# A change to a kernel

A Trainium2 kernel in Tile. Each change is traced through the code before it is run; then its result is given, and at the end why.

## The inputs

From the reference program:

~~~python
D_MODEL = 1024
BATCH = 1
SEQ = 512
DEPTH = 2
HEAD_DIM = 64
CONV_CH = D_MODEL // 4
CONV_WIDTH = 31
ATT_WIDTH = 3 * D_MODEL // 8
N_ATT_HEADS = ATT_WIDTH // HEAD_DIM
DILATION_PAIRS = ((128, 1), (512, 4), (2048, 16))
ATT_BLOCK = 128
ALIBI_MAX_EXP = 8.0
MASK_VALUE = -1e30
REC_WIDTH = 3 * D_MODEL // 8
REC_KEY_DIM = 64
REC_VAL_DIM = 64
N_REC_HEADS = REC_WIDTH // REC_VAL_DIM
REC_KEY_WIDTH = N_REC_HEADS * REC_KEY_DIM
REC_CHUNK = 64
F_TINY = 1e-30
MIX_WIDTH = CONV_CH + ATT_WIDTH + REC_WIDTH
IN_SPLITS = (CONV_CH, CONV_CH, ATT_WIDTH, ATT_WIDTH, ATT_WIDTH,
             REC_KEY_WIDTH, REC_KEY_WIDTH, REC_KEY_WIDTH, REC_WIDTH, REC_WIDTH)
IN_COLS = sum(IN_SPLITS)
D_FF = ((8 * D_MODEL // 3 + 127) // 128) * 128
FFN_CONV_WIDTH = 3
N_MOD = 6
EPS = 1e-6
kernel_name = "hybrid_conv_dilattn_hgrn2_encoder"
_drawn_inputs = setup_inputs
def setup_inputs(seed: int = 0) -> dict:
    key = jax.random.key(seed)
    ks = jax.random.split(key, 18)
    f32 = jnp.float32
    D = D_MODEL
    def nrm(k, shape, scale):
        return jax.random.normal(k, shape, f32) * scale
    return {
        "x": nrm(ks[0], (BATCH, SEQ, D), 1.0),
        "c": nrm(ks[1], (BATCH, D), 1.0),
        "w_ada": nrm(ks[2], (DEPTH, D, N_MOD * D), 0.5 * D ** -0.5),
        "b_ada": nrm(ks[3], (DEPTH, N_MOD * D), 0.02),
        "norm1_w": 1.0 + nrm(ks[4], (DEPTH, D), 0.05),
        "w_in": nrm(ks[5], (DEPTH, D, IN_COLS), D ** -0.5),
        "conv_a_w": nrm(ks[6], (DEPTH, CONV_WIDTH, CONV_CH), CONV_WIDTH ** -0.5),
        "conv_a_b": nrm(ks[7], (DEPTH, CONV_CH), 0.02),
        "ln_a_w": 1.0 + nrm(ks[8], (DEPTH, CONV_CH), 0.05),
        "ln_a_b": nrm(ks[9], (DEPTH, CONV_CH), 0.02),
        "lb_gamma": nrm(ks[10], (DEPTH, 2, REC_KEY_WIDTH), 1.0),
        "rec_norm_w": 1.0 + nrm(ks[11], (DEPTH, REC_WIDTH), 0.05),
        "w_out": nrm(ks[12], (DEPTH, MIX_WIDTH, D), MIX_WIDTH ** -0.5),
        "norm2_w": 1.0 + nrm(ks[13], (DEPTH, D), 0.05),
        "w_up": nrm(ks[14], (DEPTH, D, 2 * D_FF), D ** -0.5),
        "conv_f_w": nrm(ks[15], (DEPTH, FFN_CONV_WIDTH, 2 * D_FF), FFN_CONV_WIDTH ** -0.5),
        "w_down": nrm(ks[16], (DEPTH, D_FF, D), D_FF ** -0.5),
        "final_norm_w": 1.0 + nrm(ks[17], (D,), 0.05),
    }
def setup_inputs(seed=0):
    import zlib
    import numpy as np
    out = dict(_drawn_inputs(seed))
    spreads = {}
    factors = {'norm1_w': 3.777,
     'conv_a_b': 8.0,
     'ln_a_w': 21.875,
     'ln_a_b': 49.546,
     'lb_gamma': 4.865,
     'rec_norm_w': 6.388,
     'norm2_w': 8.0}
    for name, (base, spread) in spreads.items():
        noise = np.random.default_rng([zlib.crc32(name.encode()), seed]).standard_normal(out[name].shape)
        drawn = base * np.exp(spread * noise) if base else spread * noise
        out[name] = __import__('jax').numpy.asarray(drawn.astype(out[name].dtype))
    for name, factor in factors.items():
        out[name] = (out[name] * factor).astype(out[name].dtype)
    return out
~~~

## The kernel

This version passes the check below. Parts that the changes do not touch are left out, as marked.

~~~python
from contextlib import ExitStack
import numpy as np
import concourse.bass as bass
import concourse.tile as tile
from concourse import mybir
from concourse.masks import make_identity
F32 = mybir.dt.float32
F32R = mybir.dt.float32r
U8 = mybir.dt.uint8
AF = mybir.ActivationFunctionType
ALU = mybir.AluOpType
AX = mybir.AxisListType
PSUM = bass.MemoryType.PSUM
L = 2
D = 1024
T = 512
KD = D // 128
NIN = 28
NFF = 22
NH = 6
EPS = 1e-6
TINY = 1e-30
CW = 31
BW = 896
A_VAL, A_GATE, Q_ATT, K_ATT, V_ATT, Q_REC, Z_F, Z_B, I_REC, G_REC = 0, 2, 4, 7, 10, 13, 16, 19, 22, 25
FIRST = [I_REC, A_GATE, Z_F, Z_B, Q_REC, G_REC]
REST = [A_VAL, A_GATE + 1, A_VAL + 1, Q_ATT, K_ATT, V_ATT,
        Z_F + 1, Z_B + 1, Q_REC + 1, I_REC + 1, G_REC + 1, Q_ATT + 1, K_ATT + 1, V_ATT + 1,
        I_REC + 2, G_REC + 2, Q_REC + 2, Z_F + 2, Z_B + 2, Q_ATT + 2, K_ATT + 2, V_ATT + 2]
UPFIRST = 3
GROUPS = [(0, 5), (5, 10), (10, 14), (14, 18), (18, 22)]
OUT1, OUT2 = [5, 2, 6, 3], [0, 1, 4, 7]
H2 = T // 2
BUFFERS = dict(wr=(4, 3), wh=(4, 4), wl=(4, 4), hx=(4, 8), qk=(4, 3), PT=(4, 4), KK=(4, 1), QQ=(4, 1), S=(4, 1),
               TT=(6, 1), ao=(2, 2), vr=(2, 2), va=(2, 1), bias=(4, 2), wa=(4, 1), tmp=(2, 5), P=(2, 2), sc=(1, 1),
               ap=(4.25, 1), acc=(2, 2), sm=(0.03125, 8), km=(2, 1), gs=(2, 3), qr=(2, 2), t2=(2, 2))
ORDER = ["wh", "wl", "wa", "bias", "wr", "tmp", "km", "P", "ap", "acc", "gs", "qr", "vr", "va", "ao", "t2", "sc",
         "hx", "PT", "TT", "qk", "KK", "QQ", "S", "sm"]
MTAG = ["qk", "PT", "KK", "QQ", "S", "TT"]
P_N1, P_BADA, P_CW, P_CB, P_LW, P_LB, P_RW, P_N2, P_FW = 0, 8, 56, 118, 120, 122, 124, 127, 135
P_LAYER = P_FW + 3 * 2 * NFF
P_FINAL = L * P_LAYER
P_GAM = P_FINAL + 8
NPAR = P_GAM + 2 * L * 3
def mix(ap, off, dims):
    return bass.AP(tensor=ap.tensor, offset=ap.offset + off, ap=[ap.ap[0]] + [list(d) for d in dims])
def size(ap):
    n = 1
    for d in ap.shape[1:]:
        n *= d
    return n
def span(ap):
    lo = hi = ap.offset % ap.ap[0][0]
    for s, n in ap.ap[1:]:
        if s > 0:
            hi += s * (n - 1)
        else:
            lo += s * (n - 1)
    return lo, hi
SLACK = 0.5
LAG = 5
ADAF = 0.2
WAR = 0.1
CM = 1.0
CP = 2.5
FINE = 1
WA = 5
SM = 0.2
HK = 8
L0 = 1
BP = 0.5
WM = 4
ADAG = 0.0
ADAH = 0.0
ADAI = 0.0
EV = 0.5
RP = 1.0
AP = 2.0
DM = 1.0
ADAP = 1.0
ADAM = 2.0
BIAS = 0.8
NPE = 5
ADA_ORDER = list(range(16, 24)) + [x for k in range(8) for x in (32 + k, 24 + k)]
ADA_PE = [t for i, t in enumerate(ADA_ORDER) if (i + 1) * NPE // 24 > i * NPE // 24]
class Clock:
    SETS = {AF.Exp: "exp", AF.Sigmoid: "sig", AF.Sqrt: "sqrt", AF.Gelu: "gelu"}
    def __init__(self):
        self.t = dict(PE=0.0, DVE=0.0, ACT=0.0, POOL=0.0)
        self.w = {}
        self.last = {}
        self.avail = {}
        self.psum = set()
        self.set = None
    @staticmethod
    def hop(a, b):
        if a == "PE":
            return 0.0 if b == "PE" else 0.2
        return 0.0 if a == "DMA" else 0.33 if b == "PE" else 0.13
    def written(self, ap, eng=None):
        lo, hi = span(ap)
        return max((t + self.hop(e, eng) for a, b, t, e in self.w.get(ap.tensor.name, ())
                    if a <= hi and lo <= b), default=None)
# ... lines 104 to 119 left out
        ps = any(a.tensor.name in self.psum for a in ins + [out])
# ... lines 121 to 136 left out
    def __init__(self, clock, real, name):
        self.clock, self.real, self.name = clock, real, name
    def __getattr__(self, op):
        f = getattr(self.real, op)
        def call(*a, **k):
            r = f(*a, **k)
            out = k["out"] if "out" in k else a[0]
            aps = [v for v in list(a) + list(k.values()) if isinstance(v, bass.AP)]
            outs = [out] + ([k["accum_out"]] if "accum_out" in k else [])
            ins = [v for v in aps if all(v is not o for o in outs)]
            func = k.get("func", next((v for v in a if isinstance(v, type(AF.Exp))), None))
            self.clock.issue(self.name, self.clock.cost(self.name, op, out, ins, k, func), outs, ins)
            return r
        return call
class Kernel:
    def __init__(self, ctx, tc, a):
        self.tc, self.nc, self.a = tc, tc.nc, a
        nc = self.nc
        self.clk = Clock()
# ... lines 156 to 159 left out
        def pool(name, bufs, **kw):
            return ctx.enter_context(tc.tile_pool(name=name, bufs=bufs, **kw))
        self.one = pool("one", 1)
        self.ps = pool("ps", 1, space=PSUM)
        self.free_slots, self.slot, self.count = {}, {}, 0
        for tag, (kb, n) in BUFFERS.items():
# ... lines 166 to 172 left out
    def place(self):
        for tag in ORDER:
            for o in self.free_slots[tag]:
                self.one.tile([128, o["size"]], F32, tag=o["name"], name=o["name"] + "_0")
    def sb(self, shape, tag, dt=F32):
        q = [o for t in ([tag] if isinstance(tag, str) else tag) for o in self.free_slots[t]]
        o = min(q, key=lambda x: x["last"])
        self.free_slots[o["tag"]].remove(o)
        self.count += 1
        t = o["pool"].tile([128, o["size"]], dt, tag=o["name"], name=f"{o['name']}_{self.count}")
        name = t.tensor.name
        self.slot[name] = o
        if o["pool"] is self.ps:
            self.clk.psum.add(name)
        self.clk.avail[name] = o["last"] + WAR
        n = 1
        for d in shape[1:]:
            n *= d
        v = t[:, :n]
        if len(shape) == 3:
            v = v.rearrange("p (a b) -> p a b", b=shape[2])
        elif len(shape) == 4:
            v = v.rearrange("p (a b c) -> p a b c", b=shape[2], c=shape[3])
        return v
    def pst(self, tag, shape=(128, 512)):
        return self.sb(list(shape), tag)
    def give(self, *tiles):
        for t in tiles:
            o = self.slot.pop(t.tensor.name)
            o["last"] = max(o["last"], self.clk.last.get(t.tensor.name, 0.0))
            self.free_slots[o["tag"]].append(o)
    def room(self, tags, n=1):
        q = [x for tag in ([tags] if isinstance(tags, str) else tags) for x in self.free_slots[tag]]
        if len(q) < n:
            return None
        return sorted(x["last"] for x in q)[n - 1]
    def dma(self, out, in_, eng=None):
        (eng or self.nc.sync).dma_start(out=out, in_=in_)
        c = self.clk
        sb = out if in_.tensor.name in self.a_names else in_
        t = max(c.t.get("DMA", 0.0), c.t["PE"], c.written(sb) or 0.0, c.avail.get(sb.tensor.name, 0.0)) + size(sb) * sb.shape[0] * 4 / 350e3
        c.t["DMA"] = t
        if sb is out:
            lo, hi = span(out)
            c.w.setdefault(out.tensor.name, []).append((lo, hi, t + (4.5 if eng is self.nc.gpsimd else 2.4), "DMA"))
        c.last[sb.tensor.name] = t + 2.0
    def shift(self, out, in_):
        self.nc.sync.dma_start(out=out.bitcast(F32), in_=in_.bitcast(F32))
        c = self.clk
        t = max(c.t.get("DMA", 0.0), c.t["PE"], c.written(in_) or 0.0) + size(in_) * in_.shape[0] * 4 / 350e3
        c.t["DMA"] = t
        lo, hi = span(out)
        c.w.setdefault(out.tensor.name, []).append((lo, hi, t + 2.4, "DMA"))
        c.last[out.tensor.name] = t + 2.4
    def mm(self, out, lhsT, rhs, start, stop, **kw):
        self.nc.tensor.matmul(out, lhsT=lhsT, rhs=rhs, start=start, stop=stop, **kw)
        n, m = size(out), out.shape[0]
        c = 0.009 + n * 0.000408 if rhs.dtype == F32R else n * 0.00168 * {32: 0.5, 64: 0.51}.get(m, 1.0)
        self.clk.issue("PE", c, [out], [lhsT, rhs])
    def transpose(self, out, in_):
        self.nc.tensor.transpose(out, in_, self.ident)
        self.clk.issue("PE", 0.109, [out], [in_])
    def spawn(self, gen, prio, slack=0.0):
        th = dict(gen=gen, prio=prio, need=(), slack=slack)
        self.threads.append(th)
        self.threads.sort(key=lambda x: x["prio"])
        return th
# ... lines 240 to 263 left out
    def advance(self, th):
        try:
            th["need"] = next(th["gen"])
        except StopIteration:
            th["over"] = True
            self.threads.remove(th)
    def run_threads(self):
        now = 0.0
        while self.threads:
            now = max(now, self.clk.t["PE"])
            best = None
            for th in self.threads:
                r = self.ready(th)
                if r is None:
                    continue
                if r <= now + 0.05:
                    best = (r, th)
                    break
                if best is None or r < best[0]:
                    best = (r, th)
            assert best, "every thread waits"
            now = max(now, best[0])
            self.advance(best[1])
    def queue_chunks(self, chunks, wide):
        self.chunks, self.wide, self.cur_chunk = chunks, wide, 0
        self.raw, self.wt, self.loaded = {}, {}, set()
    def load_chunk(self, i):
        t = self.sb([128, 1024], "wr")
        src = self.chunks[i]
        self.dma(t[:, :src.shape[1]], src)
        self.raw[i] = t[:, :src.shape[1]]
    def loader(self):
        for i in range(len(self.chunks)):
            if i not in self.loaded:
                yield ("wr",)
                self.loaded.add(i)
                self.load_chunk(i)
    def splitter(self):
        for i in range(len(self.chunks)):
            more = MTAG + ["bias", "wa", "ap"] if i in self.wide else []
            yield (lambda: 0.0 if i in self.raw and i <= self.cur_chunk + (WA if i in self.wide else 3) else None,)
            t = self.raw.pop(i)
            yield (t, [["wh"] + more, 1], [["wl"] + more, 1])
            hi = self.sb([128, 1024], ["wh"] + more, F32R)[:, :t.shape[1]]
            self.copy(hi, t)
            yield (hi, DM, [["wl"] + more, 1])
            lo = self.sb([128, 1024], ["wl"] + more, F32R)[:, :t.shape[1]]
            self.v.tensor_tensor(out=lo, in0=t, in1=hi.bitcast(F32), op=ALU.subtract)
            self.give(t)
            self.wt[i] = (hi, lo)
    def next_chunks(self, n=1):
        i = self.cur_chunk
        self.cur_chunk += n
        yield (lambda: 0.0 if all(j in self.wt for j in range(i, i + n)) else None,)
        return [self.wt.pop(j) for j in range(i, i + n)]
    def faster(self, out, in_, act, dve):
        c = self.clk
        w = c.written(in_) or 0.0
        ps = in_.tensor.name in c.psum
        n = size(in_)
        ta = max(c.t["ACT"], w) + 0.000833 * n + (0.05 if ps else 0.093)
        td = max(c.t["DVE"], w) + (0.00104 if ps else 0.00053) * n + 0.07
        (act if ta <= td + BIAS else dve)()
    def scaled(self, out, in_, scale):
        self.faster(out, in_, lambda: self.s.activation(out, in_, AF.Copy, scale=scale),
                    lambda: self.v.tensor_scalar(out, in_, scale, None, ALU.mult))
    def shifted(self, out, in_, bias):
        self.faster(out, in_, lambda: self.s.activation(out, in_, AF.Identity, bias=bias),
                    lambda: self.v.tensor_scalar(out, in_, bias, None, ALU.add))
    def copy(self, out, in_):
        self.faster(out, in_, lambda: self.s.copy(out, in_), lambda: self.v.tensor_copy(out, in_))
    def block(self, ps, w, c0, act, first, last, start=None):
        wh, wl = w
        ah, al = act
        s = slice(c0, c0 + 128)
        wide = size(ps) > H2
# ... lines 340 to 347 left out
    def split_act(self, src, tile2):
        self.copy(tile2[:, 0], src)
        self.v.tensor_tensor(out=tile2[:, 1], in0=src, in1=tile2[:, 0].bitcast(F32), op=ALU.subtract)
    def setup(self):
        nc, one = self.nc, self.one
        def const(name, shape, value):
            t = one.tile(shape, F32, name=name)
            nc.gpsimd.memset(t, value)
            return t
        self.x = [one.tile([128, T], F32, name=f"x{k}") for k in range(KD)]
        self.par = one.tile([128, NPAR], F32, name="par")
        self.cb = one.tile([128, D], F32, name="cb")
        self.msk = one.tile([128, 5, 128], U8, name="msk")
        self.eps = const("eps", [128, 1], EPS)
        self.onesD = const("onesD", [128, 128], 1.0 / D)
        self.mean32 = const("mean32", [128, 1], 1.0 / 32)
        self.onesC = const("onesC", [128, 128], 1.0 / 256)
        self.ident = one.tile([128, 128], F32, name="ident")
        make_identity(nc, self.ident)
        self.dummy = one.tile([128, 1], F32, name="dummy")
        self.st = [const(f"st{d}", [128, 3, 128], 0.0) for d in range(2)]
        self.mod = [one.tile([128, 48], F32, name=f"mod{l}") for l in range(L)]
        self.amul = [one.tile([128, 16], F32, name=f"amul{l}") for l in range(L)]
        self.cT = one.tile([128, 2, KD], F32, name="cT")
        self.lb = one.tile([128, 3, 2, 6], F32, name="lb")
    def bounds(self):
        g = self.par[:, P_GAM:P_GAM + 12].rearrange("p (l j) -> p l j", l=2)
        yield (self.par, lambda: self.clk.written(self.h[KD - 1]))
        lw = self.one.tile([128, 3, 6], F32, name="lw")
        v = self.v
        v.tensor_tensor(out=lw[:, 0], in0=g[:, 0], in1=g[:, 1], op=ALU.max)
        for l in range(2):
            v.tensor_tensor(out=lw[:, 1 + l], in0=g[:, l], in1=lw[:, 0], op=ALU.subtract)
        yield (lw[:, 1:3],)
        self.s.activation(lw[:, 1:3], lw[:, 1:3], AF.Exp)
        yield (lw[:, 1:3],)
        v.tensor_tensor(out=lw[:, 0], in0=lw[:, 1], in1=lw[:, 2], op=ALU.add)
        v.reciprocal(lw[:, 0], lw[:, 0])
        for l in range(2):
            v.tensor_tensor(out=lw[:, 1 + l], in0=lw[:, 1 + l], in1=lw[:, 0], op=ALU.mult)
        v.tensor_tensor(out=lw[:, 2], in0=lw[:, 1], in1=lw[:, 2], op=ALU.add)
        for l in range(2):
            v.tensor_tensor(out=self.lb[:, 0, l], in0=lw[:, 1 + l], in1=lw[:, 1], op=ALU.subtract)
        v.tensor_scalar(self.lb[:, 1], self.lb[:, 0], -1.0, 1.0, ALU.mult, ALU.add)
        v.tensor_scalar(self.lb[:, 2], self.lb[:, 0], -1.0, TINY, ALU.mult, ALU.add)
    def masks(self):
        yield ("PT", lambda: self.clk.written(self.h[KD - 1]))
        t = self.sb([128, 5, 128], "PT")
        self.dma(t, self.a["masks"])
        yield (t,)
        self.copy(self.msk, t)
        self.give(t)
    def pcol(self, l, off, i=0):
        c = l * P_LAYER + off + i
        return self.par[:, c:c + 1]
    def ada_load(self, l, t, tag, eng=None):
        w = self.sb([128, D], tag)
        if l == 0 and t in ADA_PE:
            self.dma(w, self.a["w_sh0"][KD + ADA_PE.index(t)].rearrange("p k c -> p (k c)"), eng)
        else:
            self.dma(w, self.a["w_ada"][l, t], eng)
        return w
    def ada_tile(self, l, t, w):
        self.v.tensor_tensor_reduce(out=w, in0=w, in1=self.cb, scale=1.0, scalar=self.pcol(l, P_BADA, t),
                                    op0=ALU.mult, op1=ALU.add, accum_out=self.mod[l][:, t:t + 1])
        self.ada_mul(l, t)
        self.give(w)
    def ada_pe(self, l, t, w):
        w = w.rearrange("p (k c) -> p k c", c=128)
        ps = self.pst("m")
# ... lines 418 to 422 left out
        u = self.sb([128, 128], "tmp")
# ... lines 424 to 432 left out
    def ada_mul(self, l, t):
        k = t % 8
        if t // 8 in (1, 4):
            j = 0 if t // 8 == 1 else 8
            nw = self.pcol(l, P_N1 if j == 0 else P_N2, k)
            self.v.scalar_tensor_tensor(self.amul[l][:, j + k:j + k + 1], self.mod[l][:, t:t + 1], 1.0, nw,
                                        ALU.add, ALU.mult)
# ... lines 440 to 455 left out
    def sq_acc(self, k, acc, s):
        if k == 0:
            self.s.activation(acc[:, s], self.x[k][:, s], AF.Square)
            return ()
        sq = self.sb([128, T], "tmp")
        self.s.activation(sq[:, s], self.x[k][:, s], AF.Square)
        return (sq,)
    def sq_add(self, sq, acc, s):
        for t in sq:
            self.v.tensor_tensor(out=acc[:, s], in0=acc[:, s], in1=t[:, s], op=ALU.add)
            self.give(t)
    def preload(self, func):
        self.s.activation(self.dummy, self.eps, func)
    def rstd(self, sums, s):
        yield tuple(t[:, s] for t in sums) + ("m2", "tmp", "sm")
        ps = self.pst("m2", [128, 2, 512])
        self.mean_sq(ps[:, 0], sums, s, True, True)
        d = yield from self.roots(ps[:, 0], s)
        yield from self.spread(ps[:, 1], d)
        self.give(d)
        yield (ps[:, 1, :s.stop - s.start],)
        return ps
    def mean_sq(self, ps, sums, s, first, last):
        n = (s.stop - s.start) // 128
        for j, t in enumerate(sums):
            for i in range(n):
                c = s.start + 128 * i
                self.mm(ps[:, i:i + 1], t[:, c:c + 128], self.onesD[:, :1], first and i + j == 0,
                        last and i == n - 1 and j == len(sums) - 1)
    def roots(self, ps, s):
        n = (s.stop - s.start) // 128
        m = self.sb([128, n], "sm")
        yield (ps[:, :n],)
        self.s.activation(m, ps[:, :n], AF.Sqrt, bias=self.eps)
        yield (m,)
        self.v.reciprocal(m, m)
        d = self.sb([128, n, 128], "tmp")
        for i in range(n):
            self.v.tensor_scalar(d[:, i], self.ident, m[:, i:i + 1], float(D), ALU.mult, ALU.mult)
        self.give(m)
        return d
    def spread(self, ps, d):
        for i in range(0, d.shape[1], 2):
            yield (d[:, i:i + 2],)
            self.mm(ps[:, 128 * i:128 * i + 256], self.onesD, d[:, i:i + 2].rearrange("p i t -> p (i t)"), True, True)
    def modulate(self, l, which, k, r, h2, s):
        base = 24 * which
        sh = self.mod[l][:, base + k:base + k + 1]
        am = self.amul[l][:, 8 * which + k:8 * which + k + 1]
        u = self.sb([128, T], "tmp")
        self.v.scalar_tensor_tensor(u[:, s], self.x[k][:, s], am, r, ALU.mult, ALU.mult)
        self.s.activation(h2[:, 0, s], u[:, s], AF.Identity, bias=sh)
        yield
        self.v.scalar_tensor_tensor(h2[:, 1, s], u[:, s], sh, h2[:, 0, s].bitcast(F32), ALU.add, ALU.subtract)
        self.give(u)
        yield
    def out_thread(self, k, r, s):
        o = self.x[k]
        self.v.scalar_tensor_tensor(o[:, s], o[:, s], self.par[:, P_FINAL + k:P_FINAL + k + 1], r,
                                    ALU.mult, ALU.mult)
        self.dma(self.a["out"][:, k, s], o[:, s])
# ... lines 517 to 562 left out
                self.h.append(self.sb([128, 2, T], "hx", F32R))
# ... lines 564 to 603 left out
    def tile_gemm(self, acts, done=()):
        w, = yield from self.next_chunks()
        yield ([self.gtags],)
        ps = self.pst(self.gtags)
        for k, act in enumerate(acts):
            yield (w[0], w[1], act[0], act[1])
            yield from self.block(ps, w, k * 128, act, k == 0, k == len(acts) - 1)
            if done:
                self.give(done[k])
        self.give(*w)
        return ps
    def residual(self, l, off, n, ps, s=slice(0, T)):
        g = self.mod[l][:, off + n:off + n + 1]
        self.v.scalar_tensor_tensor(self.x[n][:, s], ps[:, s], g, self.x[n][:, s], ALU.mult, ALU.add)
        self.give(ps)
    def start(self):
# ... lines 620 to 622 left out
        self.sc, self.sh = {}, {}
        def load_ada(k):
            self.sc[k] = self.ada_load(0, 8 + k, tags)
            self.sh[k] = self.sb([128, KD, 128], tags)
            self.dma(self.sh[k], a["w_sh0"][k])
# ... lines 628 to 636 left out
        self.h = [self.sb([128, 2, T], "hx", F32R) for _ in range(KD)]
        crep = self.sb([128, KD, 32], "sc")
        self.s.activation(self.cT[:, 1], self.cT[:, 0], AF.Sigmoid)
        v.tensor_tensor(out=self.cT[:, 0], in0=self.cT[:, 0], in1=self.cT[:, 1], op=ALU.mult)
        diag = self.sb([128, KD, 128], "TT")
# ... lines 642 to 645 left out
        v.tensor_copy(crep, self.cT[:, 0].unsqueeze(2).to_broadcast([128, KD, 32]))
        def more():
            for k in range(3, KD):
                yield ([tags, 2],)
                load_ada(k)
# ... lines 651 to 656 left out
                sq = self.sb([128, T], "tmp")
# ... lines 658 to 684 left out
        def scales():
            for k in range(KD):
                yield (lambda: 0.0 if k in self.sc else None,)
                yield (self.sc[k], self.cb, SM)
                self.ada_tile(0, 8 + k, self.sc.pop(k))
# ... lines 690 to 710 left out
        def mods():
            for k in range(KD):
                for s in (halves if k < HK else [slice(0, T)]):
                    yield (self.amul[0][:, k:k + 1], self.mod[0][:, k:k + 1], acc[:, s], "tmp", DM)
                    m = self.modulate(0, 0, k, acc[:, s], self.h[k], s)
                    next(m)
                    yield (self.h[k][:, 0, s],)
                    next(m)
            self.give(acc)
# ... lines 720 to 734 left out
        for n, ps in zip(FIRST, pss):
# ... lines 736 to 752 left out
        yield from self.last_group(l, 16, [self.mixed[k] for k in OUT2], (l, 1))
    def finish_mixed(self, k, src):
        yield (lambda: 0.0 if self.open else None,)
        yield ("hx", src)
        t = self.sb([128, 2, T], "hx", F32R)
        self.copy(t[:, 0], src)
        yield (t[:, 0], DM)
        self.v.tensor_tensor(out=t[:, 1], in0=src, in1=t[:, 0].bitcast(F32), op=ALU.subtract)
        self.give(src)
        self.mixed[k] = (t[:, 0], t[:, 1])
    def evac(self, l, n, ps):
        cur, v, sc = self.cur, self.v, self.s
# ... lines 765 to 776 left out
            t = self.sb([128, T], "tmp")
# ... lines 778 to 780 left out
        elif n >= Z_F:
            d, p = (0, n - Z_F) if n < Z_B else (1, n - Z_B)
            yield (ps, "tmp") + (("KK", "TT") if d == 0 else (lambda: 0.0 if ("KK", p) in cur else None,))
            s = self.sb([128, T], "tmp")
            if d == 0:
                cur["KK", p] = self.sb([128, 2, T], "KK")
                cur["TT", p] = self.sb([128, 3, T], "TT")
            KK, TT = cur["KK", p], cur["TT", p]
# ... lines 789 to 797 left out
            if d == 0:
                self.shifted(TT[:, 2], s, lb)
            self.give(s)
            yield (KK[:, d], DM)
            self.scaled(KK[:, d], KK[:, d], oml)
            if d:
                cur["zb", p] = True
        elif n >= V_ATT:
            p = n - V_ATT
            yield (ps, "tmp")
            t = self.sb([128, T], "tmp")
            self.copy(t, ps)
            self.give(ps)
            cur["Va", p] = self.spawn(self.to_tokens(t, "va"), 0, SLACK)
            yield (lambda: 0.0 if ("qa", p) in cur and ("ka", p) in cur else None,)
            self.spawn(self.att(l, p), AP, SLACK)
        elif n >= Q_ATT:
            q = n < K_ATT
            p = n - Q_ATT if q else n - K_ATT
            own = [slice(0, 64), slice(64, 128)]
            if q:
                yield (ps, "qk")
                t = self.sb([128, 2, T], "qk", F32R)
                for hd in range(2):
                    sc.activation(t[own[hd], hd], ps[own[hd]], AF.Copy, scale=-0.125)
                for hd in range(2):
                    yield (t[:, hd], DM)
                    v.scalar_tensor_tensor(t[own[1 - hd], hd], ps[own[hd]], -0.125, t[own[hd], hd].bitcast(F32),
                                           ALU.mult, ALU.subtract)
            else:
                yield (ps, ["qk", 2])
                t = [self.sb([128, 2, T], "qk", F32R) for _ in range(2)]
                for hd in range(2):
                    self.copy(t[hd][own[hd], 0], ps[own[hd]])
                for hd in range(2):
                    yield (t[hd][:, 0], DM)
                    v.tensor_tensor(out=t[hd][own[hd], 1], in0=ps[own[hd]], in1=t[hd][own[hd], 0].bitcast(F32),
                                    op=ALU.subtract)
            self.give(ps)
            if not q:
                for hd in range(2):
                    yield (t[hd],)
                    self.shift(t[hd][own[1 - hd]], t[hd][own[hd]])
            cur["qa" if q else "ka", p] = t
        elif n >= A_GATE:
            yield (ps, "acc")
            s = self.sb([128, T], "acc")
            sc.activation(s, ps, AF.Sigmoid)
            self.give(ps)
            cur["ag", n - A_GATE] = s
        else:
            if n == 0:
# ... lines 850 to 852 left out
                self.gp.memset(cur["apad"][:, :, T + CW // 2:], 0.0)
            yield (ps, lambda: 0.0 if ("ag", n) in cur and "apad" in cur else None)
            yield (cur["ag", n], DM)
            v.tensor_tensor(out=cur["apad"][:, n, CW // 2:CW // 2 + T], in0=ps, in1=cur["ag", n], op=ALU.mult)
            self.give(ps)
            self.th["conv", n] = self.spawn(self.conv(l, n), CP, SLACK)
        for p in range(3):
            if ("rec", p) not in self.th and all((k, p) in cur for k in ("gs", "V", "zb", "q")):
                self.th["rec", p] = self.spawn(self.rec(l, p), RP, SLACK)
    def to_tokens(self, t, tag):
        yield (t, "m", tag)
        pt = self.pst("m", [128, 4, 128])
        for c in range(4):
            self.transpose(pt[:, c], t[:, c * 128:(c + 1) * 128])
        self.give(t)
        o = self.sb([128, 4, 128], tag)
        self.cur[tag] = o
        yield (pt,)
        self.copy(o, pt)
        self.give(pt)
    def conv(self, l, n):
# ... lines 874 to 896 left out
        sq = [self.sb([128, T], "tmp") for _ in range(2)]
# ... lines 898 to 910 left out
        for i in range(2):
            yield (0.3, "tmp")
            lw, lb = self.pcol(l, P_LW, i), self.pcol(l, P_LB, i)
            v.tensor_tensor(out=acc[i], in0=acc[i], in1=r, op=ALU.mult)
            v.tensor_scalar(acc[i], acc[i], lw, lb, ALU.mult, ALU.add)
            s = self.sb([128, T], "tmp")
            self.s.activation(s, acc[i], AF.Sigmoid)
# ... lines 918 to 921 left out
    def rec(self, l, p):
        cur = self.cur
        v, mm = self.v, self.mm
        KK, TT, q = cur.pop(("KK", p)), cur.pop(("TT", p)), cur.pop(("q", p))
        yield (cur.pop(("V", p)), "QQ", "km", "S", "sc")
        V = cur["vr"]
        QQ = self.sb([128, 2, T], "QQ")
        kd = self.sb([128, T], "km")
        v.tensor_tensor(out=kd, in0=KK[:, 0], in1=KK[:, 1], op=ALU.add)
        for d in range(2):
            v.tensor_tensor(out=QQ[:, d], in0=q, in1=TT[:, 1 - d], op=ALU.mult)
        S = self.sb([128, 2, 4, 128], "S")
        sc = self.sb([128, 2, 4, 32], "sc")
        def scores(lhs, rhs, w):
            ps = self.pst("m2", [128, 2, 512])
            for c in range(4):
                for hd in range(2):
                    for j in range(4):
                        mm(ps[32 * j:32 * j + 32, hd, c * w:(c + 1) * w], lhs(hd, c * 128 + 32 * j),
                           rhs(hd, c * 128 + 32 * j), True, True, tile_position=(64 * hd, 32 * j))
            return ps[:, :, :4 * w].rearrange("p h (c w) -> p h c w", c=4)
        hp = lambda t, hd: t[64 * hd:64 * hd + 64]
        yield (kd, q, "m2")
        ps = scores(lambda hd, s: hp(kd, hd)[:, s:s + 32], lambda hd, s: hp(q, hd)[:, s:s + 32], 32)
        self.give(kd, q)
        h = 1
        diag = True
        for lev in range(7):
            n = T // (2 * h)
# ... lines 951 to 1003 left out
        for d in range(2):
            cs = range(3) if d == 0 else range(1, 4)
            yield (KK, "m", "tmp")
            kt_ps = self.pst("m", [128, 4, 128])
            for c in cs:
                self.transpose(kt_ps[:, c], KK[:, d, c * 128:(c + 1) * 128])
            kt = self.sb([128, 4, 128], "tmp")
            self.copy(kt[:, cs[0]:cs[-1] + 1], kt_ps[:, cs[0]:cs[-1] + 1])
            self.give(kt_ps)
            kts.append(kt)
        self.give(KK)
        for d in range(2):
            cs = range(3) if d == 0 else range(1, 4)
            kt = kts[d]
            yield (kt, "m")
            u = self.pst("m", [128, 4, 128])
            for c in cs:
                mm(u[:, c], kt[:, c], V[:, c], True, True)
            self.give(kt)
            yield (u,)
            st = self.st[d]
            seq = list(cs) if d == 0 else list(cs)[::-1]
            for i, c in enumerate(seq):
                for hd in range(2):
                    r = slice(64 * hd, 64 * hd + 64)
                    if i == 0:
                        v.tensor_copy(st[r, i, r], u[r, c, r])
                    else:
                        v.scalar_tensor_tensor(st[r, i, r], st[r, i - 1, r], TT[r, d, 128 * c:128 * c + 1], u[r, c, r],
                                               ALU.mult, ALU.add)
            self.give(u)
        self.give(TT)
        yield (self.st[0], self.st[1], S, "m")
        o = self.pst("m", [128, 4, 128])
        for c in range(4):
            for hd in range(2):
                mm(o[:, c, 64 * hd:64 * hd + 64], S[:, hd, c], V[:, c, 64 * hd:64 * hd + 64],
                   c == 0 and hd == 0, False)
            last = [x for x in ((1, c - 1) if c > 0 else None, (0, 2 - c) if c < 3 else None) if x]
            for i, (qi, si) in enumerate(last):
                mm(o[:, c], QQ[:, qi, c * 128:(c + 1) * 128], self.st[1 - qi][:, si],
                   False, c == 3 and i == len(last) - 1)
        self.give(S, QQ, V)
        yield (o, ["tmp", 2], "sm")
        sq = self.sb([128, 8, 64], "tmp")
# ... lines 1049 to 1051 left out
        on = self.sb([128, 8, 64], "tmp")
# ... lines 1053 to 1070 left out
    def att(self, l, p):
# ... lines 1072 to 1075 left out
        for hd in range(2):
            self.dma(bias[hd], self.a["bias"][2 * p + hd])
        PT = [self.sb([128, 2, T], "PT") for _ in range(4)]
        ths = []
        for hd in range(2):
# ... lines 1081 to 1085 left out
        V = cur["va"]
        yield tuple(PT) + (V, "m")
        o = self.pst("m")
        for kt in range(4):
# ... lines 1090 to 1102 left out
    def att_tile(self, q, k, b, PT, hd, qt):
        v, mm = self.v, self.mm
# ... lines 1105 to 1110 left out
        P = self.sb([128, T], "P")
# ... lines 1112 to 1117 left out
        self.s.activation(P, P, AF.Exp, scale=-1.0, bias=mn, accum_out=z)
# ... lines 1119 to 1124 left out
        for kt in range(4):
# ... lines 1126 to 1131 left out
    def ffn(self, l):
        self.gtags = ["g", "m", "m2"]
        if l + 1 < L:
            self.ada2 = self.spawn(self.ada_thread(l, range(40, 48), ["bias", "wa"], ADAF, ADAH), 4)
            order = [x for k in range(8) for x in (8 + k, k)] + list(range(16, 24)) \
                + [x for k in range(8) for x in (32 + k, 24 + k)] + list(range(40, 48))
            self.ada = self.spawn(self.ada_thread(l + 1, order, ["bias", "wa"], ADAF, ADAG), 5)
        self.m, self.gate = {}, {}
        pss = yield from self.first_group(2 * UPFIRST)
        acts = [(h[:, 0], h[:, 1]) for h in self.h]
        for j in range(UPFIRST):
            for i in range(2):
                self.spawn(self.ffn_col(l, j, i, pss[2 * j + i]), 3 if j == 0 else 4)
        for gi, (j0, j1) in enumerate(GROUPS):
            for j in range(j0, j1):
                if j >= UPFIRST:
                    for i in range(2):
                        self.spawn(self.ffn_col(l, j, i, (yield from self.tile_gemm(acts))), 3)
                if j == j0 and 0 < gi < len(GROUPS) - 1:
                    yield from self.down(l, gi - 1)
        self.give(*self.h)
        yield from self.down(l, len(GROUPS) - 2)
        if l + 1 < L:
            yield (self.ada,)
        j0, j1 = GROUPS[-1]
        yield (lambda: 0.0 if all(j in self.m for j in range(j0, j1)) else None,)
        yield from self.last_group(l, 40, [self.m[j] for j in range(j0, j1)], (l + 1, 0) if l + 1 < L else None)
    def down(self, l, gi):
        yield (self.ada2,)
        j0, j1 = GROUPS[gi]
        yield (lambda: 0.0 if all(j in self.m for j in range(j0, j1)) else None,)
        for n in range(KD):
            ps = yield from self.tile_gemm([self.m[j] for j in range(j0, j1)])
            self.residual(l, 40, n, ps)
        self.give(*[self.m[j][0] for j in range(j0, j1)])
    def ffn_col(self, l, j, i, ps):
# ... lines 1168 to 1170 left out
        t = self.sb([128, T], "tmp")
        self.s.activation(t, ps, AF.Copy, scale=w[1])
# ... lines 1173 to 1183 left out
        g = self.gate.pop(j)
        yield (g, t, [MTAG, 1], DM)
        v.tensor_tensor(out=t, in0=g, in1=t, op=ALU.mult)
        self.give(g)
        m = self.sb([128, 2, T], MTAG, F32R)
        yield (t,)
        self.copy(m[:, 0], t)
        yield (m[:, 0], DM)
        v.tensor_tensor(out=m[:, 1], in0=t, in1=m[:, 0].bitcast(F32), op=ALU.subtract)
        self.give(t)
        self.m[j] = (m[:, 0], m[:, 1])
    def main(self):
        for l in range(L):
            yield from self.mixers(l)
            yield from self.ffn(l)
    def run(self):
        a = self.a
        ch, wide = [], set()
        for l in range(L):
            wide |= set(range(len(ch), len(ch) + KD))
            ch += [a["w_in0"][l, k] for k in range(KD)] + [a["w_in"][l, n] for n in range(len(REST))]
            ch += [a["w_out1"][l, n] for n in range(KD)] + [a["w_out2"][l, k] for k in range(len(OUT2))]
            wide |= set(range(len(ch) - len(OUT2), len(ch) + KD))
            ch += [a["w_up0"][l, k] for k in range(KD)]
            up = lambda j: [a["w_up"][l, 2 * (j - UPFIRST) + i] for i in range(2)]
            dn = lambda gi: [a["w_down1"][l, n, :, GROUPS[gi][0] * 128:GROUPS[gi][1] * 128] for n in range(KD)]
            for gi, (j0, j1) in enumerate(GROUPS):
                for j in range(j0, j1):
                    if j >= UPFIRST:
                        ch += up(j)
                    if j == j0 and 0 < gi < len(GROUPS) - 1:
                        ch += dn(gi - 1)
            ch += dn(len(GROUPS) - 2) + [a["w_down2"][l, k] for k in range(GROUPS[-1][1] - GROUPS[-1][0])]
            wide |= set(range(len(ch) - GROUPS[-1][1] + GROUPS[-1][0], len(ch)))
        self.queue_chunks(ch, wide)
        with self.tc.manual_schedule():
            self.setup()
            self.spawn(self.main(), 9)
            self.run_threads()
def layout(x, c, w_ada, b_ada, norm1_w, w_in, conv_a_w, conv_a_b, ln_a_w, ln_a_b, lb_gamma, rec_norm_w,
           w_out, norm2_w, w_up, conv_f_w, w_down, final_norm_w):
    g = {k: np.asarray(v) for k, v in locals().items()}
    out = {}
    out["xT"] = g["x"][0].T.reshape(KD, 128, T).transpose(1, 0, 2)
    out["c"] = g["c"].reshape(1, D)
    out["cT"] = g["c"].reshape(KD, 128).T
    out["w_sh0"] = g["w_ada"][0].reshape(KD, 128, 48, 128).transpose(2, 1, 0, 3)[[*range(KD), *ADA_PE]]
    out["w_ada"] = g["w_ada"].transpose(0, 2, 1).reshape(L, 48, 128, D)
    def tiles(w):
        l, k, n = w.shape
        return w.reshape(l, k // 128, 128, n // 128, 128).transpose(0, 3, 2, 1, 4).reshape(l, n // 128, 128, k)
    wi = g["w_in"].reshape(L, KD, 128, NIN, 128)
    out["w_in0"] = wi[:, :, :, FIRST].reshape(L, KD, 128, len(FIRST) * 128)
    out["w_in"] = tiles(g["w_in"])[:, REST]
    wo = g["w_out"].reshape(L, KD, 128, D)
    out["w_out1"] = tiles(wo[:, OUT1].reshape(L, len(OUT1) * 128, D))
    out["w_out2"] = wo[:, OUT2]
    pairs = [t for j in range(NFF) for t in (j, NFF + j)]
    wu = g["w_up"].reshape(L, KD, 128, 2 * NFF, 128)
    out["w_up0"] = wu[:, :, :, pairs[:2 * UPFIRST]].reshape(L, KD, 128, 2 * UPFIRST * 128)
    out["w_up"] = tiles(g["w_up"])[:, pairs[2 * UPFIRST:]]
    j0 = GROUPS[-1][0]
    out["w_down1"] = tiles(g["w_down"][:, :j0 * 128])
    out["w_down2"] = g["w_down"][:, j0 * 128:].reshape(L, NFF - j0, 128, D)
    def cols(v):
        return v.reshape(-1, 128).T
    par = []
    for l in range(L):
        par += [cols(g["norm1_w"][l]), cols(g["b_ada"][l])]
        par += [g["conv_a_w"][l].reshape(CW, 2, 128).transpose(2, 1, 0).reshape(128, 2 * CW)]
        par += [cols(g[k][l]) for k in ("conv_a_b", "ln_a_w", "ln_a_b", "rec_norm_w", "norm2_w")]
        par += [g["conv_f_w"][l].reshape(3, 2 * NFF, 128).transpose(2, 1, 0).reshape(128, 6 * NFF)]
    par += [cols(g["final_norm_w"]), cols(g["lb_gamma"])]
    out["par"] = np.concatenate(par, axis=1)
    assert out["par"].shape[1] == NPAR
    s, t = np.arange(128)[:, None] % 32, np.arange(128)[None, :] % 32
    out["masks"] = np.stack([(s // (2 * h) == t // (2 * h)) & (s // h != t // h) for h in (1, 2, 4, 8, 16)],
                            1).astype(np.float32)
    d = np.abs(np.arange(BW)[None, :] - 384 - np.arange(128)[:, None])
    m = (d <= 64).astype(np.float64) + ((d % 4 == 0) & (d <= 256)) + (d % 16 == 0)
    slope = 2.0 ** (-8.0 * np.arange(1, NH + 1) / NH)
    out["bias"] = np.where(m > 0, slope[:, None, None].astype(np.float32) * d - np.log(np.maximum(m, 1)),
                           1e30).astype(np.float32)
    return {k: np.ascontiguousarray(v) for k, v in out.items()}
def build(tc, aps):
    with ExitStack() as ctx:
        Kernel(ctx, tc, aps).run()
def kernel(**inputs):
    import concourse.bacc as bacc
    from concourse.bass_utils import run_bass_kernel_spmd
    arrays = layout(**inputs)
    nc = bacc.Bacc("TRN2", target_bir_lowering=False, num_devices=1, dynamic_dma_scratch_size=1024)
    aps = {k: nc.dram_tensor(k, v.shape, mybir.dt.from_np(v.dtype), kind="ExternalInput").ap()
           for k, v in arrays.items()}
    aps["out"] = nc.dram_tensor("out", (128, KD, T), F32, kind="ExternalOutput").ap()
    with tile.TileContext(nc) as tc:
        build(tc, aps)
    r = run_bass_kernel_spmd(nc, [arrays], core_ids=[0])
    y = r.results[0]["out"]
    return np.ascontiguousarray(y.transpose(1, 0, 2).reshape(D, T).T).reshape(1, T, D)
~~~

## The check

Each version is built for the chip and then run in the instruction-level simulator with its race detector on. The run must end, and the outputs must be finite and agree with the reference within bounds. A version can fail by a data race, a semaphore race, a deadlock, NaN or inf, wrong values, a read of memory that it has not written, or a refusal by the build. The simulator fills memory that was never written with NaN and refuses most reads of bytes that still belong to an earlier tile. Tile gives a tile its slot at its first write; tiles of one tag take their slots in the order in which the code first writes them, while other ready work may be reordered; a deadlock over slots is found when the kernel is built.

## Change 1, to the kernel above

~~~diff
--- before.py
+++ after.py
@@ -31,7 +31,7 @@
 GROUPS = [(0, 5), (5, 10), (10, 14), (14, 18), (18, 22)]
 OUT1, OUT2 = [5, 2, 6, 3], [0, 1, 4, 7]
 H2 = T // 2
-BUFFERS = dict(wr=(4, 3), wh=(4, 4), wl=(4, 4), hx=(4, 8), qk=(4, 3), PT=(4, 4), KK=(4, 1), QQ=(4, 1), S=(4, 1),
+BUFFERS = dict(wr=(4, 5), wh=(4, 4), wl=(4, 4), hx=(4, 8), qk=(4, 3), PT=(4, 4), KK=(4, 1), QQ=(4, 1), S=(4, 1),
                TT=(6, 1), ao=(2, 2), vr=(2, 2), va=(2, 1), bias=(4, 2), wa=(4, 1), tmp=(2, 5), P=(2, 2), sc=(1, 1),
                ap=(4.25, 1), acc=(2, 2), sm=(0.03125, 8), km=(2, 1), gs=(2, 3), qr=(2, 2), t2=(2, 2))
 ORDER = ["wh", "wl", "wa", "bias", "wr", "tmp", "km", "P", "ap", "acc", "gs", "qr", "vr", "va", "ao", "t2", "sc",
@@ -216,6 +216,15 @@
             lo, hi = span(out)
             c.w.setdefault(out.tensor.name, []).append((lo, hi, t + (4.5 if eng is self.nc.gpsimd else 2.4), "DMA"))
         c.last[sb.tensor.name] = t + 2.0
+    def add_dma(self, out, in_):
+        self.nc.gpsimd.dma_start(out=out.bitcast(F32), in_=in_, accum_op=ALU.add)
+        c = self.clk
+        t = max(c.t.get("ADD", 0.0), c.t["PE"], c.written(out) or 0.0) + size(in_) * in_.shape[0] * 4 / 200e3
+        c.t["ADD"] = t
+        lo, hi = span(out)
+        l = c.w.setdefault(out.tensor.name, [])
+        l[:] = [e for e in l if not (lo <= e[0] and e[1] <= hi)] + [(lo, hi, t + 3.0, "DMA")]
+        c.last[in_.tensor.name] = c.last[out.tensor.name] = t + 3.0
     def shift(self, out, in_):
         self.nc.sync.dma_start(out=out.bitcast(F32), in_=in_.bitcast(F32))
         c = self.clk
@@ -284,8 +293,8 @@
             assert best, "every thread waits"
             now = max(now, best[0])
             self.advance(best[1])
-    def queue_chunks(self, chunks, wide):
-        self.chunks, self.wide, self.cur_chunk = chunks, wide, 0
+    def queue_chunks(self, chunks, wide, by_dma):
+        self.chunks, self.wide, self.by_dma, self.cur_chunk = chunks, wide, by_dma, 0
         self.raw, self.wt, self.loaded = {}, {}, set()
     def load_chunk(self, i):
         t = self.sb([128, 1024], "wr")
@@ -306,9 +315,14 @@
             yield (t, [["wh"] + more, 1], [["wl"] + more, 1])
             hi = self.sb([128, 1024], ["wh"] + more, F32R)[:, :t.shape[1]]
             self.copy(hi, t)
-            yield (hi, DM, [["wl"] + more, 1])
+            yield (hi, [["wl"] + more, 1]) + (() if i in self.by_dma else (DM,))
             lo = self.sb([128, 1024], ["wl"] + more, F32R)[:, :t.shape[1]]
-            self.v.tensor_tensor(out=lo, in0=t, in1=hi.bitcast(F32), op=ALU.subtract)
+            if i in self.by_dma:
+                self.s.activation(lo, hi.bitcast(F32), AF.Copy, scale=-1.0)
+                yield (lo,)
+                self.add_dma(lo, t)
+            else:
+                self.v.tensor_tensor(out=lo, in0=t, in1=hi.bitcast(F32), op=ALU.subtract)
             self.give(t)
             self.wt[i] = (hi, lo)
     def next_chunks(self, n=1):
@@ -366,6 +380,7 @@
         make_identity(nc, self.ident)
         self.dummy = one.tile([128, 1], F32, name="dummy")
         self.st = [const(f"st{d}", [128, 3, 128], 0.0) for d in range(2)]
+        self.su = [one.tile([128, 3, 64], F32, name=f"su{d}") for d in range(2)]
         self.mod = [one.tile([128, 48], F32, name=f"mod{l}") for l in range(L)]
         self.amul = [one.tile([128, 16], F32, name=f"amul{l}") for l in range(L)]
         self.cT = one.tile([128, 2, KD], F32, name="cT")
@@ -816,28 +831,28 @@
             p = n - Q_ATT if q else n - K_ATT
             own = [slice(0, 64), slice(64, 128)]
             if q:
-                yield (ps, "qk")
+                yield (ps, "qk", "tmp")
                 t = self.sb([128, 2, T], "qk", F32R)
+                lo = self.sb([128, T], "tmp", F32R)
+                sc.activation(t, ps.unsqueeze(1).to_broadcast([128, 2, T]), AF.Copy, scale=-0.125)
+                yield (t[:, 0], DM)
+                v.scalar_tensor_tensor(lo, ps, -0.125, t[:, 0].bitcast(F32), ALU.mult, ALU.subtract)
+                self.give(ps)
+                yield (lo,)
                 for hd in range(2):
-                    sc.activation(t[own[hd], hd], ps[own[hd]], AF.Copy, scale=-0.125)
-                for hd in range(2):
-                    yield (t[:, hd], DM)
-                    v.scalar_tensor_tensor(t[own[1 - hd], hd], ps[own[hd]], -0.125, t[own[hd], hd].bitcast(F32),
-                                           ALU.mult, ALU.subtract)
+                    self.shift(t[own[1 - hd], hd], lo[own[hd]])
+                self.give(lo)
             else:
                 yield (ps, ["qk", 2])
                 t = [self.sb([128, 2, T], "qk", F32R) for _ in range(2)]
+                self.copy(t[0][:, 0], ps)
+                yield (t[0][:, 0], DM)
+                v.tensor_tensor(out=t[0][:, 1], in0=ps, in1=t[0][:, 0].bitcast(F32), op=ALU.subtract)
+                self.give(ps)
+                yield (t[0],)
                 for hd in range(2):
-                    self.copy(t[hd][own[hd], 0], ps[own[hd]])
-                for hd in range(2):
-                    yield (t[hd][:, 0], DM)
-                    v.tensor_tensor(out=t[hd][own[hd], 1], in0=ps[own[hd]], in1=t[hd][own[hd], 0].bitcast(F32),
-                                    op=ALU.subtract)
-            self.give(ps)
-            if not q:
-                for hd in range(2):
-                    yield (t[hd],)
-                    self.shift(t[hd][own[1 - hd]], t[hd][own[hd]])
+                    self.shift(t[1][own[hd]], t[0][own[1]])
+                self.shift(t[0][own[1]], t[0][own[0]])
             cur["qa" if q else "ka", p] = t
         elif n >= A_GATE:
             yield (ps, "acc")
@@ -928,8 +943,7 @@
         QQ = self.sb([128, 2, T], "QQ")
         kd = self.sb([128, T], "km")
         v.tensor_tensor(out=kd, in0=KK[:, 0], in1=KK[:, 1], op=ALU.add)
-        for d in range(2):
-            v.tensor_tensor(out=QQ[:, d], in0=q, in1=TT[:, 1 - d], op=ALU.mult)
+        v.tensor_tensor(out=QQ, in0=q.unsqueeze(1).to_broadcast([128, 2, T]), in1=TT[:, 1:], op=ALU.mult)
         S = self.sb([128, 2, 4, 128], "S")
         sc = self.sb([128, 2, 4, 32], "sc")
         def scores(lhs, rhs, w):
@@ -1018,19 +1032,22 @@
             yield (kt, "m")
             u = self.pst("m", [128, 4, 128])
             for c in cs:
-                mm(u[:, c], kt[:, c], V[:, c], True, True)
+                for hd in range(2):
+                    r = slice(64 * hd, 64 * hd + 64)
+                    mm(u[r, c, :64], kt[:, c, r], V[:, c, r], True, True, tile_position=(0, 64 * hd))
             self.give(kt)
             yield (u,)
-            st = self.st[d]
+            st, su = self.st[d], self.su[d]
             seq = list(cs) if d == 0 else list(cs)[::-1]
-            for i, c in enumerate(seq):
-                for hd in range(2):
-                    r = slice(64 * hd, 64 * hd + 64)
-                    if i == 0:
-                        v.tensor_copy(st[r, i, r], u[r, c, r])
-                    else:
-                        v.scalar_tensor_tensor(st[r, i, r], st[r, i - 1, r], TT[r, d, 128 * c:128 * c + 1], u[r, c, r],
-                                               ALU.mult, ALU.add)
+            self.s.copy(su[:, 0], u[:, seq[0], :64])
+            yield (su[:, 0],)
+            for i, c in enumerate(seq[1:]):
+                v.scalar_tensor_tensor(su[:, i + 1], su[:, i], TT[:, d, 128 * c:128 * c + 1], u[:, c, :64],
+                                       ALU.mult, ALU.add)
+            yield (su[:, 1:],)
+            for hd in range(2):
+                r = slice(64 * hd, 64 * hd + 64)
+                self.s.copy(st[r, :, r], su[r])
             self.give(u)
         self.give(TT)
         yield (self.st[0], self.st[1], S, "m")
@@ -1198,10 +1215,11 @@
             yield from self.ffn(l)
     def run(self):
         a = self.a
-        ch, wide = [], set()
+        ch, wide, by_dma = [], set(), set()
         for l in range(L):
             wide |= set(range(len(ch), len(ch) + KD))
             ch += [a["w_in0"][l, k] for k in range(KD)] + [a["w_in"][l, n] for n in range(len(REST))]
+            by_dma |= set(range(len(ch) - len(REST), len(ch) + KD))
             ch += [a["w_out1"][l, n] for n in range(KD)] + [a["w_out2"][l, k] for k in range(len(OUT2))]
             wide |= set(range(len(ch) - len(OUT2), len(ch) + KD))
             ch += [a["w_up0"][l, k] for k in range(KD)]
@@ -1215,7 +1233,7 @@
                         ch += dn(gi - 1)
             ch += dn(len(GROUPS) - 2) + [a["w_down2"][l, k] for k in range(GROUPS[-1][1] - GROUPS[-1][0])]
             wide |= set(range(len(ch) - GROUPS[-1][1] + GROUPS[-1][0], len(ch)))
-        self.queue_chunks(ch, wide)
+        self.queue_chunks(ch, wide, by_dma)
         with self.tc.manual_schedule():
             self.setup()
             self.spawn(self.main(), 9)
@@ -1272,7 +1290,7 @@
     import concourse.bacc as bacc
     from concourse.bass_utils import run_bass_kernel_spmd
     arrays = layout(**inputs)
-    nc = bacc.Bacc("TRN2", target_bir_lowering=False, num_devices=1, dynamic_dma_scratch_size=1024)
+    nc = bacc.Bacc("TRN2", target_bir_lowering=False, num_devices=1, dynamic_dma_scratch_size=4096)
     aps = {k: nc.dram_tensor(k, v.shape, mybir.dt.from_np(v.dtype), kind="ExternalInput").ap()
            for k, v in arrays.items()}
     aps["out"] = nc.dram_tensor("out", (128, KD, T), F32, kind="ExternalOutput").ap()
~~~

### Trace

1. The diff in order.
- BUFFERS: `wr=(4, 3)` becomes `wr=(4, 5)`, two more 4 KiB slots.
- `add_dma` is new: a gpsimd DMA with `accum_op=ALU.add` into an F32 view.
- `queue_chunks` takes `by_dma`; `splitter` gets a branch that writes `lo` as -hi and adds `t` by DMA.
- `setup` gets `su0`, `su1`, each [128, 3, 64] F32.
- `evac`, Q: one broadcast activation into `t`, a `tmp` tile `lo`, two shifts. K: `t[0]` filled whole, three shifts.
- `rec`: one broadcast multiply reading `TT[:, 1:]`; per-head 64-column state matmuls into `u[r, c, :64]`; the recurrence moves to `su`, then is copied to `st`.
- `run` fills `by_dma`.
- `dynamic_dma_scratch_size` goes from 1024 to 4096.

2. Does SBUF still hold everything? `place` makes one tile of the `one` pool for each slot, so the slots do not overlay one another. The running total in KiB with the new `wr` is: wr 20, wh 36, wl 52, hx 84, qk 96, PT 112, KK 116, QQ 120, S 124, TT 130, ao 134, vr 138, va 140, bias 148, wa 152, tmp 162, P 166, sc 167, ap 171.25, acc 175.25, sm 175.5, km 177.5, gs 183.5, qr 187.5, t2 191.5. That is 196096 bytes. The units are confirmed by `sb([128, 1024], "wr")`, which is 4096 bytes, and by apad's 2*(512+30) floats = 4336 bytes inside 4.25 KiB.

3. The constants from `setup` and `bounds`, in bytes per partition: x0..x7 16384; par, where P_LAYER = 135+132 = 267 and NPAR = 534+8+12 = 554, 2216; cb 4096; msk 640; onesD, onesC, ident 1536; st 3072; su 1536; mod 384; amul 128; cT 64; lb 144; lw 72; eps, mean32, dummy 12. The sum is 30284. The total is 196096+30284 = 226380. Rounding each tile up to 32 bytes adds 84 for the three scalars, 24 for par, 16 for lb and 24 for lw, which gives 226528.

4. What is the limit? The Trainium skill's SBUF page gives 224 KiB active per partition on trn2, 229376 bytes, less the scratch for software DMA descriptors, a per-partition carveout of 16 KiB by default. The kernel sets that scratch to 4096 here. That leaves 225280. Against 226528 the shortage is 1248 bytes; without any rounding it is 1100 bytes. Cross-check on the old version: 226528-8192-1536 = 216800, plus 1024 is 217824, so 11552 bytes were free. The growth is 8192+1536+3072 = 12800. The old version fits and the new one does not. With scratch left at 1024 the new total would be 227552 and would fit, so the result depends on the last hunk being charged per partition. Tiles hidden in left-out lines could only raise the sum.

5. Accumulating DMA: is it legal and ordered? The Trainium skill's DMA page ties accumulation to the software path, and `self.nc.gpsimd.dma_start` takes it. Both sides are F32 through `bitcast(F32)`. The activation writes `lo`, the DMA reads and writes it, and the later matmul reads it; these are three accesses to one tile, for which Tile makes the waits. `give(t)` only returns the slot to the bookkeeping; the next `load_chunk` write still waits on the DMA's read. The value is -hi + t, the same as the subtraction. The PE therefore gets the same residual bits apart from any rounding the old F32R write made, and hi + lo loses nothing.

6. `by_dma` range: `len(ch) - len(REST)` to `len(ch) + KD` covers the 22 `w_in` chunks (width 1024) and the 8 `w_out1` chunks (width 512). `hi` and `lo` are both cut to `t.shape[1]`, so the shapes agree.

7. Q: are both halves right? The activation puts hi on all 128 partitions of both planes. `lo` is computed from `t[:, 0]` before any shift. Shift hd=0 writes `t[64:128, 0]` from `lo[0:64]`; hd=1 writes `t[0:64, 1]` from `lo[64:128]`. The old layout had own hi on `own[hd]` and lo on the other half of plane hd, so it is unchanged. The PSUM read with a zero step is a single PSUM input. The `tmp` slot is asked for in the yield before it is taken.

8. K: `t[1][own[0]]` and `t[1][own[1]]` both come from `t[0][own[1]]`, then `t[0][own[1]]` is overwritten from `t[0][own[0]]`. The last shift must follow the two reads; it is a write after a read on the same tile, tracked by Tile. Every byte of both tiles is written before use.

9. `QQ`: old plane 0 used TT[1], and plane 1 used TT[0]. The new plane 1 uses TT[2]. For d == 0 `self.shifted(TT[:, 2], s, lb)` writes it, so it is not unwritten. Whether it equals TT[0] at this point rests on left-out lines of `evac`, which stay unjudged.

10. State matmuls: `kt[:, c, r]` is 128x64, the output starts at partition 0 or 64, and `tile_position=(0, 64 * hd)` agrees. Each is a single start/stop matmul with no accumulation to lose. For d=0, seq is 0,1,2: su[0]=u[0], su[1]=su[0]*TT+u[1], su[2]=su[1]*TT+u[2]. For d=1, seq is 3,2,1 with the same slots. The copies `st[r, :, r]` from `su[r]` are 3x64 on each side, and the off-diagonal blocks stay at the memset zero. The columns of `u` that are read are all written.

11. Weighing: steps 5 to 8 and 10 show no fault, and step 9 leaves one equality open. The space sum fails before any instruction matters: 226528 bytes of tiles plus 4096 of scratch is 230624 against 229376. The forecast is that the build will refuse the kernel for want of SBUF space. The uncertainty is how the builder charges the scratch, since the excess is only 1248 bytes.

Verdict before the run: the build refuses it (chance of passing: 35 in 100).

### Result

The version was refused by the build.

~~~text
ValueError: Not enough space for pool "one" with 221.21875 kb per partition, max_allocated=0 in MemoryType.SB. There was 219.8740234375 kb per partition left
  Pool allocated at kernel.py:161
  line 1298, in kernel: build(tc, aps)
  line 1287, in build: with ExitStack() as ctx:
~~~

## Trying a fix

Steps 2 to 4 found it: 221.21875 kb is their 226528 bytes exactly. The 219.8740234375 kb left is 225151, so the shortage is 1377. One `wr` slot, 4096 bytes, covers it; four still exceed the old three, and `su` and the larger DMA scratch stay.

~~~diff
--- before.py
+++ after.py
@@ -32,5 +32,5 @@
 OUT1, OUT2 = [5, 2, 6, 3], [0, 1, 4, 7]
 H2 = T // 2
-BUFFERS = dict(wr=(4, 5), wh=(4, 4), wl=(4, 4), hx=(4, 8), qk=(4, 3), PT=(4, 4), KK=(4, 1), QQ=(4, 1), S=(4, 1),
+BUFFERS = dict(wr=(4, 4), wh=(4, 4), wl=(4, 4), hx=(4, 8), qk=(4, 3), PT=(4, 4), KK=(4, 1), QQ=(4, 1), S=(4, 1),
                TT=(6, 1), ao=(2, 2), vr=(2, 2), va=(2, 1), bias=(4, 2), wa=(4, 1), tmp=(2, 5), P=(2, 2), sc=(1, 1),
                ap=(4.25, 1), acc=(2, 2), sm=(0.03125, 8), km=(2, 1), gs=(2, 3), qr=(2, 2), t2=(2, 2))
~~~

With `wr=(4, 4)` pool "one" needs 222432 bytes of 225151, leaving 2719 free. The loader takes whatever slots exist, and three sufficed before, so no slot deadlock should follow. What the refusal may have hidden is the first real run of the accumulating DMA, the per-head state matmuls and `TT[:, 1:]` in `rec`, whose equality with the old planes rests on left-out lines. Passing is likely, not certain. Chance of passing: 77 in 100.

The patched version passed the check.

The pass bears out the forecast: one `wr` slot less cures the shortage. It was not run on a chip. It gives up one of the change's two extra load buffers, and any overlap that slot allowed. Lowering `dynamic_dma_scratch_size` to 2048 would also cover 1377 bytes by the sums, but was not tried. The accumulating DMA and `TT[:, 1:]` passed only within the whole version.

## Why change 1 failed

The rule that decides is one of space: in a pool with one buffer per tag, each tag holds the bytes of its largest tile as long as the pool is open, here for the whole kernel, and their sum must fit in what the partition has left once the DMA scratch is taken out. It comes from the builder's allocator and the active size on the Trainium skill's SBUF page. Before the change, the smaller `wr`, the absent `su` tiles and the lower scratch left a margin of more than 11000 bytes.

On a chip. The build refuses this version, so no program exists and nothing reaches a chip.

The trace in hindsight. The forecast was right. Step 4 decided it, on the slot and constant sums of steps 2 and 3.

Step 4 is false in "That leaves 225280": the message leaves 225151. So "the shortage is 1248 bytes" should read 1377, and the unrounded "1100" should read 1229. Step 11 repeats "the excess is only 1248 bytes". If the same 129 bytes are missing in the old version, step 4's "11552 bytes were free" should read 11423; its conclusion that the old version fits stands.

The result fits a scratch charge of 4096 bytes per partition, with 129 more bytes unexplained. It settles that no unseen tile added to the pool's total. Step 9 left one equality open, resting on left-out lines of `evac`; the patched version keeps `TT[:, 1:]` and its outputs agree with the reference within bounds.

To carry over. When a change adds slots or constant tiles or raises `dynamic_dma_scratch_size`, add the whole pool up in bytes with each slot rounded up to 32, and take the scratch off the 224 KiB per partition before comparing. Here the builder left 129 bytes less than that, so a fit by a smaller margin is not certain.
